# A change to a kernel

A Trainium2 kernel in Tile. Each change is traced through the code before it is run; then its result is given, and at the end why.

## The inputs

From the reference program:

~~~python
D_MODEL = 1024
BATCH = 1
SEQ = 512
DEPTH = 2
GRID_W = 64
CTX_LEN = 256
HEAD_DIM = 64
D_MIX = D_MODEL
RWKV_WIDTH = D_MIX // 4
RWKV_HEADS = RWKV_WIDTH // HEAD_DIM
RWKV_LORA_W = 64
RWKV_LORA_A = 64
RWKV_LORA_G = 128
RWKV_IN = 3 * RWKV_WIDTH + RWKV_LORA_W + RWKV_LORA_A + RWKV_LORA_G
RWKV_SPLITS = (RWKV_WIDTH, 2 * RWKV_WIDTH, 3 * RWKV_WIDTH, 3 * RWKV_WIDTH + RWKV_LORA_W, 3 * RWKV_WIDTH + RWKV_LORA_W + RWKV_LORA_A)
CONV_W = 3
GN_EPS = 64e-5
S5_WIDTH = D_MIX // 4
S5_CH = 16
S5_GROUPS = S5_WIDTH // S5_CH
S5_STATE = 64
ATT_WIDTH = D_MIX - RWKV_WIDTH - S5_WIDTH
ATT_HEADS = ATT_WIDTH // HEAD_DIM
ATT_KV_HEADS = 2
ATT_GQ = ATT_HEADS // ATT_KV_HEADS
WINDOW = 128
ATT_BLOCK = 128
ROPE_BASE = 10000.0
IN_SPLITS = (RWKV_IN, RWKV_IN + S5_WIDTH, RWKV_IN + S5_WIDTH + ATT_WIDTH, RWKV_IN + S5_WIDTH + ATT_WIDTH + ATT_KV_HEADS * HEAD_DIM)
D_IN = IN_SPLITS[-1] + ATT_KV_HEADS * HEAD_DIM
N_GROUPS = 4
EXPERTS_PER_GROUP = 8
TOP_K_EXPERT = 2
N_MOD = 6
~~~

## The kernel

This version passes the check below. Parts that the changes do not touch are left out, as marked.

~~~python
import itertools
import math
from contextlib import ExitStack
import numpy as np
import concourse.bass as bass
import concourse.tile as tile
from concourse import mybir
from concourse.masks import make_identity
F32 = mybir.dt.float32
BF = mybir.dt.bfloat16
I32 = mybir.dt.int32
F32R = mybir.dt.float32r
# ... lines 13 to 17 left out
D = 1024
CT, LT = 256, 512
T = CT + LT
NE, FE = 32, 512
SL = 768
ALPHA = 4.0 ** 0.25
EM05 = math.exp(-0.5)
SEGS = ((0, 256), (256, 512))
class K:
    def __init__(self, tc, a):
        self.tc, self.nc, self.a = tc, tc.nc, a
        self.dr = {}
        self.stream = ('m', 8)
    def dram(self, name, shape, dt=F32):
        if name not in self.dr:
            self.dr[name] = self.nc.dram_tensor(name, shape, dt).ap()
        return self.dr[name]
    def bank(self):
        return self.ps.tile([128, 512], F32, name='b_' + self.stream[0], tag='b_' + self.stream[0], bufs=self.stream[1])
    def pool(self, name, st, **kw):
        return st.enter_context(self.tc.tile_pool(name=name, bufs=1, reuse_waits="tile", **kw))
# ... lines 39 to 57 left out
def rsqrt(k, out, x, eps, p=128):
    nc = k.nc
    n = x.free_size() if hasattr(x, 'free_size') else x.shape[1]
    nc.gpsimd.tensor_scalar(out, x, float(eps), None, op0=ALU.add)
    nc.gpsimd.tensor_tensor(out, out, k.mh[0:p, 0:n], op=ALU.pow)
def mod_c(k):
# ... lines 64 to 77 left out
    for l in range(2):
        bc = k.cp.tile([128, 16], F32, name='bmc%d' % l)
        nc.scalar.dma_start(bc, k.a['b_mod'][l, 0:2048].rearrange("(j p) -> p j", p=128))
        k.cols.append((k.cp.tile([128, 2, 8, 2], F32, name='cols%d' % l), bc))
def mod_unit(k, l, mp, c0, n, bufs=2):
    nc = k.nc
    wt = mp.tile([128, 8, n], F32, name='wmod', bufs=bufs)
# ... lines 85 to 91 stand in the diff
    for kk in range(8):
        g = kk % 4
        nc.tensor.matmul(p[32 * g:32 * g + 32, :], k.cc[:, kk, :], wt[:, kk, :], start=kk < 4, stop=kk >= 4, tile_position=(0, 32 * g))
    r = mp.tile([128, n], F32, name='mres', bufs=bufs)
    nc.scalar.copy(r, p)
# ... lines 97 to 110 left out
def x_tile(k, l, xT, i, x):
# ... lines 112 to 114 left out
    for h in range(2):
# ... lines 116 to 118 left out
        for j in range(4):
            kk = 4 * h + j
# ... lines 121 to 129 left out
    wt, at = None, None
# ... lines 131 to 157 left out
        st = ALU.is_gt if d == 0 else ALU.is_lt
# ... lines 159 to 171 left out
def rwkv_weights(k, l, rp):
    nc, a = k.nc, k.a
    wa = rp.tile([128, 2, 256], F32, name='wa2')
    nc.scalar.dma_start(wa[0:64], a['rwkv_w2'][l].rearrange("d r n -> r d n"))
    nc.scalar.dma_start(wa[64:128], a['rwkv_a2'][l].rearrange("d r n -> r d n"))
    g2 = rp.tile([128, 256], F32, name='g2')
    nc.scalar.dma_start(g2, a['rwkv_g2'][l])
    pb = {}
    for n in ('w0', 'a0'):
        pb[n] = rp.tile([128, 512], F32, name='b_' + n)
        nc.scalar.dma_start(pb[n], row(a['rwkv_' + n][l].rearrange("d n -> (d n)")).to_broadcast([128, 512]))
    for n, w in (('k_k', 256), ('k_a', 256), ('gn_w', 256), ('gn_b', 256)):
        pb[n] = rp.tile([128, w], F32, name='b_' + n)
        nc.scalar.dma_start(pb[n], row(a['rwkv_' + n][l]).to_broadcast([128, w]))
    pb['r_k'] = rp.tile([128, 256], F32, name='b_rk')
# ... lines 187 to 193 left out
def conv_sink(k, P, cv, cvd, m, s, p, n):
# ... lines 195 to 197 left out
    nc.scalar.activation(o[:, :n], p[:, :n], AF.Copy, scale=cv[:, m, 1:2])
    nc.vector.scalar_tensor_tensor(o[:, 1:n], p[:, 0:n - 1], cv[:, m, 0:1], o[:, 1:n], op0=ALU.mult, op1=ALU.add)
    nc.vector.scalar_tensor_tensor(o[:, 0:n - 1], p[:, 1:n], cv[:, m, 2:3], o[:, 0:n - 1], op0=ALU.mult, op1=ALU.add)
    to_tiles(k, cvd, m, c0, n, o)
# ... lines 202 to 212 stand in the diff
    atd = k.dram('atd%d' % l, [12, 128, 2, 256])
    def sigmoid(t):
        A.activation(t, t, AF.Tanh, scale=0.5)
        V.tensor_scalar(t, t, 0.5, 0.5, op0=ALU.mult, op1=ALU.add)
    GM, VT, GL = {}, {}, {}
    SB = 3
    FS, GS = streams
    bon, Ytm = {}, {}
    inv_o = k.dram('inv_out', [96, 64, 64])
    inv_t = k.dram('inv_t', [96, 32, 32])
    batches = (((0, 1, 2), (1, 0, 5)), ((3, 4, 5), (4, 3, 2)))
    slot = {(i, d): 6 * b + 3 * d + j for b in range(2) for d in range(2) for j, i in enumerate(batches[b][d])}
    F = {}
# ... lines 226 to 232 stand in the diff
        if out:
            GL[i] = P.tile([128, 128], F32, name='gl%d' % i)
            A.activation(GL[i], Cv[:, 7, :], AF.Tanh, scale=0.5)
# ... lines 236 to 250 stand in the diff
        o = slice(128 * m0, 512)
        A.copy(rk[:, o], p[:, o])
        r, kt = rk[:, 0:256], rk[:, 256:512]
        p = k.bank()
        for m in range(2):
# ... lines 256 to 266 stand in the diff
        V.tensor_tensor(kk3, kk3, ss[:, :, None].to_broadcast([128, 4, 64]), op=ALU.mult)
        c = k.bank()
        for d in range(2):
            nc.tensor.matmul(c[:, 256 * d:256 * d + 256], k.cum[d], sg[:, 256 * d:256 * d + 256], start=True, stop=True)
        pg = k.bank()
        for d in range(2):
            for q in range(2):
                j = d * 2 + q
                nc.tensor.matmul(pg[:, 2 * j:2 * j + 2], sg[:, 256 * d + 128 * q:256 * d + 128 * q + 128], k.blk, start=True, stop=True)
        gc = P.tile([128, 8], F32, name='gc%d' % i)
        A.activation(gc, pg[:, 0:8], AF.Exp)
# ... lines 278 to 299 stand in the diff
            bon[i] = P.tile([128, 4], F32, name='b4_%d' % i)
            V.tensor_reduce(bon[i], ks.rearrange("p (h n) -> p h n", h=4), axis=AX.X, op=ALU.add)
            V.tensor_tensor(rh, rh, r[:, None, :].to_broadcast([128, 2, 256]), op=ALU.mult)
        kh, bt = kd, av
        V.tensor_tensor(kh, kd, e2, op=ALU.mult)
        G.tensor_tensor(bt, av, e2, op=ALU.mult)
        G.tensor_tensor(bt, bt, kk[:, None, :].to_broadcast([128, 2, 256]), op=ALU.mult)
        for d in range(2):
# ... lines 308 to 310 left out
            nc.sync.dma_start(atd[z, :, 0], at[:, d, :])
        F[i] = at, rh, bt, kh
    def back(i):
        out = emit_ctx or i >= 2
# ... lines 315 to 325 stand in the diff
                    tr(k, p[:, 256 * s + q * 128:256 * s + q * 128 + 128], src[:, d, q * 128:q * 128 + 128])
# ... lines 327 to 340 stand in the diff
                pv = p.rearrange("p (c q s t) -> p c q s t", c=2, q=2, s=2)
                for q in range(2):
                    for cp in range(2):
                        nc.tensor.matmul(pv[:, cp, q, 0:n, :], bk[r_, q, cp].rearrange("p s t -> p (s t)"),
# ... lines 345 to 348 left out
            if out:
                nc.sync.dma_start(rec[z, :, :, 768:1024].rearrange("c p x -> p c x"), sc[:, 1].rearrange("p c h q t -> p c (h q t)"))
            p = k.bank()
            for h in range(4):
# ... lines 353 to 359 stand in the diff
        return bass.AP(tensor=ap.tensor, offset=ap.offset + s0 * 4096 + 2080 * q, ap=[[4096, 24], [64, 32], [1, 32]])
    def inverse(b):
        R = 4
        Bm = Q.tile([112, 32, 32], F32, name='Bm')
# ... lines 364 to 397 left out
    def solve(i, d):
        k.stream = (FS, GS)[d]
# ... lines 400 to 404 left out
        at = Q.tile([128, 2, 256], F32, name='atl', bufs=SB)
        nc.scalar.dma_start(at, atd[z])
        x = Q.tile([128, 4, 64], F32, name='x', bufs=SB)
        for cp in range(2):
            nc.sync.dma_start(x[64 * cp:64 * cp + 64], inv_o[s0 + 4 * cp:s0 + 4 * cp + 4].rearrange("h i t -> i h t"))
        t = Q.tile([128, 8, 32], F32, name='xt', bufs=SB)
# ... lines 411 to 413 left out
        for cp in range(2):
# ... lines 415 to 420 left out
        for cp in range(2):
# ... lines 422 to 429 left out
        W = Q.tile([128, 2, 256], F32, name='W', bufs=1)
        for cp in range(2):
# ... lines 432 to 442 left out
    S = [None, None]
    seen = set()
    def step(n, d):
        c = chain[d][n]
        i, cp = divmod(c, 2)
# ... lines 448 to 454 stand in the diff
        if n:
            k.stream = (FS, GS)[d]
# ... lines 457 to 462 left out
        if n < 11:
            k.stream = (FS, GS)[d]
            p3 = k.bank()
            for h in (0, 2, 1, 3) if d else (1, 3, 0, 2):
                q, hp = divmod(h, 2)
                nc.tensor.matmul(p3[64 * hp:64 * hp + 64, 64 * q:64 * q + 64], kb[:, 64 * h:64 * h + 64], vu[:, 64 * h:64 * h + 64],
# ... lines 469 to 485 stand in the diff
        if emit:
            late.append((n, d, i, cp, R, S0))
    late = []
    def output(n, d, i, cp, R, S0):
        own = slice(64 * cp, 64 * cp + 64)
        vu, rf = R[:, 256:512], R[:, 640:768]
        sc = R[:, 768:1024].rearrange("p (h t) -> p h t", h=4)
        k.stream = (FS, GS)[d]
# ... lines 494 to 505 left out
        if (i, cp) in seen:
            V.tensor_tensor(y[own], p4[own, 0:256], y[own], op=ALU.add)
        else:
            A.copy(y[own], p4[own, 0:256])
            seen.add((i, cp))
# ... lines 511 to 525 stand in the diff
        G.tensor_scalar(vf, vf, 1.0 / 64, 64e-5, op0=ALU.mult, op1=ALU.add)
        G.tensor_tensor(vf, vf, k.mh[:, 0:4 * n], op=ALU.pow)
        for j, i in enumerate(tiles):
            y = Ytm[i]
# ... lines 530 to 536 stand in the diff
            nc.tensor.matmul(p[:, 0:256], GL[i], g2, start=True, stop=True)
            V.tensor_tensor(y, y, p[:, 0:256], op=ALU.mult)
# ... lines 539 to 547 stand in the diff
            output(*late.pop(0))
        if n in groups and (emit_ctx or n > 3):
            finish(groups[n])
    def steps(ns):
        for n in ns:
# ... lines 553 to 557 left out
            new = late[:]
# ... lines 559 to 566 left out
    for j, i in enumerate(ahead):
        if j < 5:
            front(ahead[j + 1])
            fill('front')
        if i == 4:
# ... lines 572 to 577 stand in the diff
    fill('inverse')
    steps((0,))
    solves(0, 2)
    for n in range(1, 12):
        if n == 6:
            solves(1, 0)
        steps((n,))
# ... lines 585 to 590 stand in the diff
    nc = k.nc
    z = zp.tile([128, 3072], F32, name='zinv')
    nc.gpsimd.memset(z, 0.0)
    nc.sync.dma_start(k.dram('inv_out', [96, 64, 64]).rearrange("a i t -> (a i t)").rearrange("(p x) -> p x", p=128), z)
# ... lines 595 to 601 left out
def attn_consts(k):
# ... lines 603 to 606 left out
    for n, op in (('bl', ALU.is_lt), ('br', ALU.is_gt)):
# ... lines 608 to 617 stand in the diff
    vt = P.tile([128, 6, 128], F32, name='vta')
    for q in range(0, 6, 3):
        vT = P.tile([128, 384], F32, name='vT', tag='qr', bufs=1)
        A.dma_start(vT, kvd[:, 1, 128 * q:128 * q + 384])
# ... lines 622 to 625 left out
    def rope(x, turned, i, n):
        rp = P.tile([128, 2, 128], F32, name='rope', bufs=1)
        A.dma_start(rp, k.a['rope'][:, :, 128 * i:128 * i + 128].rearrange("s p t -> p s t"))
        sh = [128, n, 128]
        G.tensor_tensor(turned, turned, rp[:, 1:2, :].to_broadcast(sh), op=ALU.mult)
        V.tensor_tensor(x, x, rp[:, 0:1, :].to_broadcast(sh), op=ALU.mult)
        V.tensor_tensor(x, x, turned, op=ALU.add)
    kd = P.tile([128, 2, T], F32, name='kd')
# ... lines 634 to 654 left out
    def scores(u):
# ... lines 656 to 658 left out
        mx = P.tile([128, 2, 2], F32, name='mx', bufs=3)
# ... lines 660 to 689 left out
        s2 = P.tile([128, 2, 2], F32, name='s2', bufs=3)
# ... lines 691 to 714 left out
    def values(u):
# ... lines 716 to 724 left out
                                 PT[v, c // 2][:, 256 * (c % 2):256 * (c % 2) + 256], start=c == 0, stop=c == nk - 1)
# ... lines 726 to 731 stand in the diff
        if i > 0:
            keys.append((i + 1, 0))
        if i < 3:
            keys.append((i + 3, 1))
# ... lines 736 to 754 left out
    V = k.nc.vector
# ... lines 756 to 759 left out
    V.tensor_scalar(t, r, 1.4426950408889634, MAGIC, op0=ALU.mult, op1=ALU.add)
# ... lines 761 to 763 left out
    V.tensor_scalar(t, t, 127.0, 8388608.0, op0=ALU.add, op1=ALU.mult)
# ... lines 765 to 767 left out
    V.tensor_scalar(p, r, cs[7], cs[6], op0=ALU.mult, op1=ALU.add)
    for j in range(5, -1, -1):
        V.tensor_tensor(p, p, r, op=ALU.mult)
        V.tensor_scalar(p, p, cs[j], None, op0=ALU.add)
    V.tensor_tensor(out, p, i.bitcast(F32), op=ALU.mult)
# ... lines 773 to 779 left out
def s5_params(k, l, P):
    nc, a = k.nc, k.a
    V, A, G = nc.vector, nc.scalar, nc.gpsimd
# ... lines 783 to 794 left out
    def new(n, w=32):
        return P.tile([128, w], F32, name=n)
    def mul(o, x, y):
        V.tensor_tensor(o, x, y, op=ALU.mult)
# ... lines 799 to 802 left out
    V.tensor_scalar(q, r, 0.15915494309189535, MAGIC, op0=ALU.mult, op1=ALU.add)
    V.tensor_scalar(q, q, -MAGIC, None, op0=ALU.add)
    for c in (-6.28125, -1.9340515136718750e-3, -1.2556659146741148e-6):
        V.scalar_tensor_tensor(r, q, c, r, op0=ALU.mult, op1=ALU.add)
# ... lines 807 to 812 left out
    ar, ai = P.tile([128, 9, 32], F32, name='s_ar'), P.tile([128, 9, 32], F32, name='s_ai')
# ... lines 814 to 820 left out
        V.tensor_tensor(o_r, o_r, t, op=ALU.subtract)
        mul(o_i, x_r, y_i)
        mul(t, x_i, y_r)
        V.tensor_tensor(o_i, o_i, t, op=ALU.add)
# ... lines 825 to 846 left out
    V.tensor_tensor(den, den, t, op=ALU.add)
# ... lines 848 to 852 left out
    V.tensor_tensor(cr, cr, t, op=ALU.add)
# ... lines 854 to 856 left out
    V.tensor_tensor(ci, ci, t, op=ALU.subtract)
# ... lines 858 to 866 left out
    C = []
# ... lines 868 to 881 left out
    return dict(ar=ar, ai=ai, ais=ais, rc=rc, rs=rs, m8=m8, cr=cr, cs=cs, B=B, C=C)
def s5_tables(k, l, d, hf, z, P, Kc):
    nc = k.nc
    V, A, G = nc.vector, nc.scalar, nc.gpsimd
# ... lines 886 to 890 left out
    sh = [128, 8, 16]
# ... lines 892 to 894 left out
        V.tensor_tensor(bb[n], bb[n], t, op=ALU.add if n == 0 else ALU.subtract)
# ... lines 896 to 903 left out
    V.tensor_tensor(ep, order(z['ar'])[:, :, :, None].to_broadcast(s4), bb[0][:, :, None, :].to_broadcast(s4), op=ALU.mult)
    V.tensor_tensor(tp, order(z['ais'])[:, :, :, None].to_broadcast(s4), bb[1][:, :, None, :].to_broadcast(s4), op=ALU.mult)
    G.tensor_tensor(ep, ep, tp, op=ALU.add)
# ... lines 907 to 921 left out
    V.tensor_tensor(l1, pw(z['ar'], 0, 9)[:, :, :, None].to_broadcast(s9), c1[:, :, None, :].to_broadcast(s9), op=ALU.mult)
    V.tensor_tensor(t9, pw(z['ai'], 0, 9)[:, :, :, None].to_broadcast(s9), c2[:, :, None, :].to_broadcast(s9), op=ALU.mult)
    G.tensor_tensor(l1, l1, t9, op=ALU.add)
# ... lines 925 to 937 left out
    C = P.tile([128, 8, 96], F32, name='s_C', bufs=2)
    S = P.tile([128, 8, 96], F32, name='s_S', bufs=2)
# ... lines 940 to 945 left out
        sh = [128, 8, e]
        pc, pS = z['rc'][:, b, gd, None].to_broadcast(sh), z['rs'][:, b, gd, None].to_broadcast(sh)
        t1, t2 = C[:, :, n:n + e], S[:, :, n:n + e]
# ... lines 949 to 952 left out
        V.tensor_tensor(t1, t1, x, op=ALU.subtract)
        G.tensor_tensor(t2, S[:, :, 0:e], pc, op=ALU.mult)
        G.tensor_tensor(y, C[:, :, 0:e], pS, op=ALU.mult)
        G.tensor_tensor(t2, t2, y, op=ALU.add)
# ... lines 957 to 963 left out
def s5(k, l, P, uF, yd):
    nc, a = k.nc, k.a
    V, A, G = nc.vector, nc.scalar, nc.gpsimd
# ... lines 967 to 986 left out
def s5_half(k, l, hf, P, z, uF, zT):
    nc, a = k.nc, k.a
    V, A, G = nc.vector, nc.scalar, nc.gpsimd
# ... lines 990 to 1006 left out
    py = [k.bank() for _ in range(2)]
# ... lines 1008 to 1024 left out
        G.tensor_tensor(E, E, E2, op=ALU.add)
# ... lines 1026 to 1042 left out
    M = P.tile([128, 8, 128], F32, name='s_M', bufs=1)
# ... lines 1044 to 1050 left out
    for t0 in (0, 4):
# ... lines 1052 to 1055 left out
def brow(k, P, name, src, n=D, bufs=1):
    t = P.tile([128, n], F32, name=name, bufs=bufs)
    k.nc.scalar.dma_start(t, row(src).to_broadcast([128, n]))
    return t
def layer_norm(k, P, t, g, b):
    nc = k.nc
    st = P.tile([128, 2, 6], F32, name='ln_st', bufs=2)
    mv = P.tile([128, 2], F32, name='ln_mv', bufs=2)
    sb = P.tile([128, 2], F32, name='ln_sb', bufs=2)
    for h in range(2):
        nc.vector.bn_stats(st[:, h, :], t[:, 512 * h:512 * h + 512])
    nc.vector.bn_aggr(mv, st)
    rsqrt(k, sb[:, 0:1], mv[:, 1:2], 1e-5)
    nc.vector.tensor_scalar(sb[:, 1:2], mv[:, 0:1], sb[:, 0:1], -1.0, op0=ALU.mult, op1=ALU.mult)
    nc.scalar.activation(t, t, AF.Identity, bias=sb[:, 1:2], scale=sb[:, 0:1])
# ... lines 1071 to 1078 stand in the diff
        nc.scalar.dma_start(self.wr[:, :, 0:4], a['router_group_w'][l].rearrange("(p k) f -> p k f", k=8))
        nc.scalar.dma_start(self.wr[:, :, 4:36], a['router_expert_w'][l].rearrange("(p k) f -> p k f", k=8))
        self.br = P.tile([128, 36], F32, name='r_br')
        nc.scalar.dma_start(self.br[:, 0:4], row(a['router_group_b'][l]).to_broadcast([128, 4]))
        nc.scalar.dma_start(self.br[:, 4:36], row(a['router_expert_b'][l]).to_broadcast([128, 32]))
        self.w = k.cp.tile([128, 2, NT], F32, name='w12_%d' % l)
        self.base = k.eb
        self.scat = []
    def new(self, n, s, dt=F32, bufs=2):
        return self.P.tile(s, dt, name='r_' + n, bufs=bufs)
    def first_of(self, out, val, mx, rev, tmp, n):
        V = self.k.nc.vector
        V.scalar_tensor_tensor(tmp, val, mx, rev, op0=ALU.is_equal, op1=ALU.mult)
        m = self.new('fo%d' % n, [128, 1])
        V.tensor_reduce(m, tmp, axis=AX.X, op=ALU.max)
        V.tensor_scalar(out, tmp, m, None, op0=ALU.is_equal)
    def tile(self, t, hT):
        k, nc, new = self.k, self.k.nc, self.new
        V = nc.vector
        p = k.bank()
        for kk in range(0, 8, 2):
# ... lines 1100 to 1111 left out
        nc.scalar.activation(ge, g, AF.Exp, bias=gm[:, 1:2], accum_out=gs)
# ... lines 1113 to 1118 left out
        V.tensor_reduce(m1, e8, axis=AX.X, op=ALU.max)
# ... lines 1120 to 1122 left out
        V.tensor_reduce(m2, e8b, axis=AX.X, op=ALU.max)
        self.first_of(o[:, 1], e8b, m2, k.rev8, t8, 8)
        w = self.w[:, :, t]
        V.tensor_tensor(d, m2, m1, op=ALU.subtract)
        nc.scalar.activation(d, d, AF.Exp)
        V.scalar_tensor_tensor(den, d, 1.0, gs, op0=ALU.add, op1=ALU.mult)
# ... lines 1129 to 1133 left out
        A = new('A', [128, 32], BF)
# ... lines 1135 to 1138 left out
        rk, tm, pf, pos = new('rk', [128, 32]), new('tm', [128, 2, 32]), new('pf', [128, 2]), new('pos', [128, 2], I32)
# ... lines 1140 to 1144 left out
        V.tensor_reduce(pf, tm, axis=AX.X, op=ALU.add)
        V.tensor_copy(pos, pf)
        for i in range(2):
# ... lines 1148 to 1151 left out
            self.scat.append(s)
    def finish(self):
        k, nc, W = self.k, self.k.nc, self.W
# ... lines 1155 to 1161 stand in the diff
        nov = W.tile([128, 32], I32, name='nov')
        V.tensor_copy(nov, nf)
        nov2 = W.tile([128, 16], I32, name='nov2')
# ... lines 1165 to 1177 stand in the diff
        pi, pv = p[:, 0:16 * NB].rearrange("p (b j) -> p b j", j=16), p[:, 16 * NB:48 * NB].rearrange("p (b e) -> p b e", e=32)
        for o in range(NB):
            tr(k, pi[:, o, :], tg[:, o].rearrange("j h s -> j (h s)"))
        ix = W.tile([128, NB, 16], I32, name='ix')
# ... lines 1182 to 1187 left out
        V.tensor_scalar(ce[0], nf, float(1 - NB), 0.0, op0=ALU.add, op1=ALU.max)
        s, q = 1, 0
        while s < 32:
            V.tensor_copy(ce[1 - q][:, 0:s], ce[q][:, 0:s])
# ... lines 1192 to 1198 stand in the diff
        V.tensor_tensor(lv, lv, ce[:, None, :].to_broadcast([128, 24, 32]), op=ALU.mult)
        V.tensor_reduce(li[:, 1], lv, axis=AX.X, op=ALU.max)
        V.tensor_tensor(li[:, 1], k.cnt, li[:, 1], op=ALU.subtract)
        V.tensor_scalar(li[:, 1], li[:, 1], float(NB), 64.0, op0=ALU.add, op1=ALU.mult)
        V.scalar_tensor_tensor(li[:, 1], li[:, 0], float(SL), li[:, 1], op0=ALU.mult, op1=ALU.add)
        V.tensor_copy(li[:, 2], ce[:, 31:32].to_broadcast([128, 24]))
        V.tensor_scalar(li[:, 0], li[:, 0], 31.0, None, op0=ALU.min)
        V.tensor_scalar(li[:, 1], li[:, 1], float(NE * SL - 64), None, op0=ALU.min)
# ... lines 1207 to 1265 stand in the diff
    k.sel2 = c.tile([128, 36], F32, name='sel2')
# ... lines 1267 to 1274 left out
    k.cnt = iota('cnt', [128, 24], F32, [[1, 24]], 0, 0)
# ... lines 1276 to 1283 left out
def empty_table(k, l, P):
    nc = k.nc
    big = P.tile([128, 384], I32, name='big')
# ... lines 1287 to 1296 left out
        for kk in range(4):
# ... lines 1298 to 1304 left out
        for kk in range(8):
# ... lines 1306 to 1318 left out
    py = k.bank()
# ... lines 1320 to 1328 left out
    def __init__(self, k, l, P, n):
        a = k.a
        self.k, self.pools, self.n, self.ws = k, [(P, n)], 0, {}
        self.src = [(a['expert_w_gate'][l], {'k': 8}, FE), (a['expert_w_up'][l], {'k': 8}, FE), (a['expert_w_down'][l], {'p': 128}, D)]
    def tile(self):
        i = self.n % sum(n for _, n in self.pools)
        self.n += 1
        for q, (P, n) in enumerate(self.pools):
            if i < n:
                return P.tile([128, 4096], F32, name='w%d' % q, bufs=n)
            i -= n
# ... lines 1340 to 1345 left out
    def get(self, e):
        w = self.ws.setdefault(e, [])
        while len(w) < 3:
            w.append(self.fetch(e, len(w)))
        return w
def experts(k, l, M, wts, rt, hd, yb, NTOK):
# ... lines 1352 to 1375 left out
    for e in range(NE + 1):
# ... lines 1377 to 1389 left out
        for b in range(1, NB):
            with tc.If(n > b - 1):
                x2 = tokens_T(k, M, xo[c // 2 % 2][b - 1][64 * (c % 2):64 * (c % 2) + 64])
# ... lines 1393 to 1396 left out
    with tc.For_i(0, m, 1) as i:
# ... lines 1398 to 1400 left out
        ti = M.tile([128, 2], I32, name='rti')
# ... lines 1402 to 1408 left out
        x2 = tokens_T(k, M, xg[0][0:64])
        ffn_down(k, M, ffn_up(k, M, x2, w[0], w[1]), w[2], di, yb)
def combine(k, l, P, w, yb, x1, put):
    nc, a = k.nc, k.a
    yf = yb.rearrange("(r h) d -> r (h d)", h=2)
    mr = k.dram('modrow%d' % l, [2, 4, 1024])
    g, b = brow(k, P, 'l2g', a['ln2_g'][l]), brow(k, P, 'l2b', a['ln2_b'][l])
    gts = {}
    t0 = 0 if l == 0 else 2
    for i in range(t0, 6):
# ... lines 1419 to 1426 left out
        nc.scalar.activation(u, u, AF.Copy, scale=w[:, 0, t:t + 1])
        nc.vector.scalar_tensor_tensor(u, v, w[:, 1, t:t + 1], u, op0=ALU.mult, op1=ALU.add)
        nc.gpsimd.tensor_tensor(u, u, gts[s], op=ALU.mult)
# ... lines 1430 to 1436 stand in the diff
    with ExitStack() as st:
        S = k.pool('s5', st)
        W = k.pool('win', st)
# ... lines 1440 to 1452 left out
                to_tiles(k, dr['qd'], m - 10, c0, n, o, nc.scalar)
# ... lines 1454 to 1456 left out
        k.stream = ('m', 3)
        proj(k, l, W, xT, sink, (8, 9))
        k.stream = ('s', 5)
        s5(k, l, S, uF, dr['yd'])
        k.stream = ('m', 3)
        proj(k, l, W, xT, sink, (10, 11, 0, 1, 2, 3, 4, 5, 6, 7, 12, 13, 14, 15))
    return dr
def trunk(tc, a, out):
    k = K(tc, a)
    nc = k.nc
    with ExitStack() as st:
        k.cp = k.pool('c', st)
# ... lines 1469 to 1473 left out
        def psum(s):
            k.ps = k.pool('ps', s, space=PSUM)
        def x_in(i):
            return a['ctx'][0, 128 * i:128 * i + 128] if i < 2 else a['x'][0, 128 * i - CT:128 * i - CT + 128]
        x2 = k.dram('x2', [T, D])
        sX = ExitStack()
        X = k.pool('xt', sX)
        xT = X.tile([128, 8, T], F32, name='xT')
        with ExitStack() as s1:
# ... lines 1483 to 1485 left out
            with ExitStack() as s2:
                mp = k.pool('mod', s2)
# ... lines 1488 to 1497 left out
        for l in range(2):
            NTOK = T if l == 0 else LT
            hd, yb, x1 = k.dram('hd%d' % l, [NTOK, D]), k.dram('yb%d' % l, [3072, 512]), k.dram('x1_%d' % l, [NTOK, D])
            with ExitStack() as s1:
                psum(s1)
                dr = input_side(k, l, X, xT)
            sX.close()
            with ExitStack() as s1:
                psum(s1)
                RW = k.pool('rw', s1)
                pb, wa, g2 = rwkv_weights(k, l, RW)
# ... lines 1509 to 1539 stand in the diff
                X = k.pool('xt', sX)
# ... lines 1541 to 1570 left out
~~~

## The check

Each version is built for the chip and then run in the instruction-level simulator with its race detector on. The run must end, and the outputs must be finite and agree with the reference within bounds. A version can fail by a data race, a semaphore race, a deadlock, NaN or inf, wrong values, a read of memory that it has not written, or a refusal by the build. The simulator fills memory that was never written with NaN and refuses most reads of bytes that still belong to an earlier tile. Tile gives a tile its slot at its first write; tiles of one tag take their slots in the order in which the code first writes them, while other ready work may be reordered; a deadlock over slots is found when the kernel is built. The race detector takes semaphore waits and drains, with what follows from them, as order. Queue order serves between TensorE's matmuls and transposes, except in the row-tile case below; on another engine it does not order a compute instruction's write after an earlier compute instruction's read, whatever the distance. It also counts as data races, when nothing orders them, two engines on one PSUM bank and 32-partition quadrant, reads included; two matmuls from different row tiles of one tiling mode into one bank and quadrant; and two Pool instructions in which different Q7 cores both read or both write the same 16 partitions, the cores being counted from each operand's start partition. A wait on an engine's compute instruction covers its earlier compute instructions. Most reads of SBUF or PSUM bytes last written under another tensor's name are refused, padding included.

## Change 1, to the kernel above

~~~diff
--- before.py
+++ after.py
@@ -85,7 +85,7 @@
     nc.sync.dma_start(wt, k.a['w_mod'][l].rearrange("(p k) n -> p k n", k=8)[:, :, c0:c0 + n])
     v, f = c0 // 1024, c0 % 512
     if v >= 2 and f == 0:
-        k.mrow = mp.tile([2, 512], F32, name='mrow', bufs=bufs)
+        k.mrow = mp.tile([2, 512], F32, name='mrow', bufs=1)
         nc.scalar.dma_start(k.mrow, row(k.a['b_mod'][l, c0:c0 + 512]).to_broadcast([2, 512]))
     b = k.bank()
     p = b[:, 0:n]
@@ -202,11 +202,14 @@
 def to_tiles(k, d, m, c0, n, o, eng=None):
     i = c0 // 128
     (eng or k.nc.sync).dma_start(d[i:i + n // 128, :, m, :].rearrange("i p t -> p i t"), o[:, :n].rearrange("p (i t) -> p i t", t=128))
-def rwkv(k, l, st, cvd, pb, wa, g2, yd, streams, fill=lambda at: None):
+def rwkv(k, l, st, cvd, pb, wa, g2, ys, streams, fill):
     nc, tc = k.nc, k.tc
     emit_ctx = l == 0
     P = k.pool('rwA', st)
-    Q = k.pool('rwB', st)
+    sS, sF = ExitStack(), ExitStack()
+    Q = k.pool('rwS', sS, side='right')
+    Fp = k.pool('rwF', sF)
+    Rp = None
     V, G, A = nc.vector, nc.gpsimd, nc.scalar
     rec = k.dram('rec%d' % l, [12, 2, 128, 1024])
     sca = k.dram('sca%d' % l, [12, 8, 128, 64])
@@ -226,7 +229,7 @@
     def front(i):
         out = emit_ctx or i >= 2
         k.stream = FS
-        Cv = Q.tile([128, 8, 128], F32, name='cvt', tag='cvt', bufs=3)
+        Cv = Fp.tile([128, 8, 128], F32, name='cvt', bufs=3)
         m0, m1 = (0, 8) if out else (2, 7)
         nc.sync.dma_start(Cv[:, m0:m1, :], cvd[i, :, m0:m1, :])
         A.activation(Cv[0:64, 6, :], Cv[0:64, 6, :], AF.Tanh)
@@ -236,15 +239,15 @@
             V.tensor_scalar(GL[i], GL[i], 0.5, 0.5, op0=ALU.mult, op1=ALU.add)
         p = k.bank()
         nc.tensor.matmul(p, Cv[0:64, 6, :], wa[0:64].rearrange("r d n -> r (d n)"), start=True, stop=True)
-        sg = Q.tile([128, 512], F32, name='sg', bufs=2)
+        sg = Fp.tile([128, 512], F32, name='sg', bufs=2)
         V.tensor_tensor(sg, p, pb['w0'], op=ALU.add)
         sigmoid(sg)
         p = k.bank()
         nc.tensor.matmul(p, Cv[64:128, 6, :], wa[64:128].rearrange("r d n -> r (d n)"), start=True, stop=True)
-        av = Q.tile([128, 2, 256], F32, name='av', bufs=3)
+        av = Fp.tile([128, 2, 256], F32, name='av', bufs=3)
         V.tensor_tensor(av.rearrange("p d n -> p (d n)"), p, pb['a0'], op=ALU.add)
         sigmoid(av)
-        rk = Q.tile([128, 512], F32, name='rk', bufs=2)
+        rk = Fp.tile([128, 512], F32, name='rk', bufs=2)
         p = k.bank()
         for m in range(m0, 4):
             tr(k, p[:, m * 128:m * 128 + 128], Cv[:, m, :])
@@ -256,11 +259,11 @@
             tr(k, p[:, m * 128:m * 128 + 128], Cv[:, 4 + m, :])
         VT[i] = P.tile([128, 256], F32, name='vt%d' % i)
         A.copy(VT[i], p[:, 0:256])
-        kk = Q.tile([128, 256], F32, name='kk', bufs=2)
-        sq = Q.tile([128, 256], F32, name='sq', bufs=1)
+        kk = Fp.tile([128, 256], F32, name='kk', bufs=2)
+        sq = Fp.tile([128, 256], F32, name='sq', bufs=1)
         G.tensor_tensor(kk, kt, pb['k_k'], op=ALU.mult)
         G.tensor_tensor(sq, kk, kk, op=ALU.mult)
-        ss = Q.tile([128, 4], F32, name='ss', bufs=2)
+        ss = Fp.tile([128, 4], F32, name='ss', bufs=2)
         V.tensor_reduce(ss, sq.rearrange("p (h n) -> p h n", h=4), axis=AX.X, op=ALU.add)
         rsqrt(k, ss, ss, 1e-12)
         kk3 = kk.rearrange("p (h n) -> p h n", h=4)
@@ -278,22 +281,22 @@
         gm = P.tile([128, 8, 2], F32, name='gm%d' % i)
         G.tensor_tensor(gm, gc[:, :, None].to_broadcast([128, 8, 2]), k.hpm[:, None, :].to_broadcast([128, 8, 2]), op=ALU.mult)
         GM[i] = (gc, gm)
-        kd = Q.tile([128, 2, 256], F32, name='kd', bufs=3)
+        kd = Fp.tile([128, 2, 256], F32, name='kd', bufs=3)
         V.scalar_tensor_tensor(kd, av, -1.0, pb['k_a'][:, None, :].to_broadcast([128, 2, 256]), op0=ALU.add, op1=ALU.mult)
         V.scalar_tensor_tensor(kd, kd, 1.0, kt[:, None, :].to_broadcast([128, 2, 256]), op0=ALU.add, op1=ALU.mult)
         cm = c.rearrange("p (d n) -> p d n", d=2)
-        at = Q.tile([128, 2, 256], F32, name='e1', bufs=3)
-        e2 = Q.tile([128, 2, 256], F32, name='e2')
+        at = Fp.tile([128, 2, 256], F32, name='e1', bufs=3)
+        e2 = Fp.tile([128, 2, 256], F32, name='e2')
         V.scalar_tensor_tensor(at, sg.rearrange("p (d n) -> p d n", d=2), EM05, cm, op0=ALU.mult, op1=ALU.add)
         A.activation(at, at, AF.Exp)
         A.activation(e2, cm, AF.Exp, scale=-1.0)
         rh = None
         if out:
-            rh = Q.tile([128, 2, 256], F32, name='e3', bufs=3)
+            rh = Fp.tile([128, 2, 256], F32, name='e3', bufs=3)
             A.activation(rh, cm, AF.Exp)
         V.tensor_tensor(at, at, kk[:, None, :].to_broadcast([128, 2, 256]), op=ALU.mult)
         if out:
-            ks = Q.tile([128, 256], F32, name='ks', tag='sq', bufs=1)
+            ks = Fp.tile([128, 256], F32, name='ks', tag='sq', bufs=1)
             G.tensor_tensor(ks, kd[:, 0], kd[:, 1], op=ALU.add)
             G.tensor_tensor(ks, ks, pb['r_k'], op=ALU.mult)
             G.tensor_tensor(ks, ks, r, op=ALU.mult)
@@ -315,11 +318,11 @@
         k.stream = GS
         at, rh, bt, kh = F.pop(i)
         n = 2 if out else 1
-        vv = Q.tile([64, 2, 256], F32, name='vv', bufs=2)
+        vv = Fp.tile([64, 2, 256], F32, name='vv', bufs=2)
         nc.scalar.dma_start(vv, rec[slot[i, 0], :, 0:64, 256:512].rearrange("c t x -> t c x"))
         for d in range(2):
             z = slot[i, d]
-            ar = Q.tile([128, 2, 2, 2, 64], F32, name='ar', bufs=2)
+            ar = Fp.tile([128, 2, 2, 2, 64], F32, name='ar', bufs=2)
             p = k.bank()
             for s, src in ((0, at), (1, rh))[0:n]:
                 for q in range(2):
@@ -327,14 +330,14 @@
                 A.copy(ar[:, s].rearrange("p c q t -> p q c t"), p[:, 256 * s:256 * s + 256].rearrange("p (q c t) -> p q c t", q=2, c=2))
             if out:
                 nc.scalar.dma_start(rec[z, :, :, 640:768].rearrange("c p x -> p c x"), ar[:, 1].rearrange("p c q t -> p c (q t)"))
-            bk = Q.tile([128, 2, 2, 2, 64], F32, name='bk', bufs=2)
+            bk = Fp.tile([128, 2, 2, 2, 64], F32, name='bk', bufs=2)
             p = k.bank()
             for s, src in ((0, bt), (1, kh)):
                 for q in range(2):
                     tr(k, p[:, 256 * s + q * 128:256 * s + q * 128 + 128], src[:, d, q * 128:q * 128 + 128])
                 pv = p[:, 256 * s:256 * s + 256].rearrange("p (q c t) -> p q c t", q=2, c=2)
                 A.copy(bk[:, :, :, 1 - s, :], pv)
-            sc = Q.tile([128, 2, 2, 2, 2, 64], F32, name='sc', tag='sc', bufs=3)
+            sc = Fp.tile([128, 2, 2, 2, 2, 64], F32, name='sc', bufs=3)
             for hp in range(2):
                 r_ = slice(64 * hp, 64 * hp + 64)
                 p = k.bank()
@@ -353,7 +356,7 @@
                 q, hp = divmod(h, 2)
                 for cp in range(2):
                     nc.tensor.matmul(p[64 * cp:64 * cp + 64, 64 * h:64 * h + 64], sc[0:64, 0, cp, hp, q, :], vv[:, cp, 64 * h:64 * h + 64], start=True, stop=True)
-            r1 = Q.tile([128, 256], F32, name='r1', bufs=2)
+            r1 = Fp.tile([128, 256], F32, name='r1', bufs=2)
             A.copy(r1, p[:, 0:256])
             nc.scalar.dma_start(atd[z, :, 1], r1)
     def dblk(ap, s0, q):
@@ -448,7 +451,7 @@
         lo = slice(64, 128)
         emit = emit_ctx or i >= 2
         S0 = S[d]
-        R = Q.tile([128, 1024], F32, name='rec', tag=('cvt', 'sc')[d], bufs=3)
+        R = Rp.tile([128, 1024], F32, name='rec%d' % d, bufs=3)
         f = 1024 if emit else 640
         nc.sync.dma_start(R[:, 0:f], rec[slot[i, d], cp, :, 0:f])
         kb, vu, xa = R[:, 0:256], R[:, 256:512], R[:, 512:640]
@@ -469,17 +472,17 @@
                                  start=True, stop=True)
             yield
             gc, gm = GM[i]
-            t = Q.tile([128, 2, 64], F32, name='st%d' % d, bufs=2)
+            t = Rp.tile([128, 2, 64], F32, name='st%d' % d, bufs=2)
             pv = p3[:, 0:128].rearrange("p (q v) -> p q v", q=2)
             if n:
                 V.tensor_tensor(t, pv, S0[1], op=ALU.add)
             else:
                 V.tensor_copy(t, pv)
             yield
-            sb = Q.tile([128, 2, 2, 64], F32, name='sb%d' % d, bufs=3)
+            sb = Rp.tile([128, 2, 2, 64], F32, name='sb%d' % d, bufs=3)
             g = gm.rearrange("p (e q c) h -> p e q c h", e=2, q=2)[:, d, :, cp, :]
             V.tensor_tensor(sb, t[:, :, None, :].to_broadcast([128, 2, 2, 64]), g[:, :, :, None].to_broadcast([128, 2, 2, 64]), op=ALU.mult)
-            sn = Q.tile([128, 2, 64], F32, name='sn%d' % d, bufs=2)
+            sn = Rp.tile([128, 2, 64], F32, name='sn%d' % d, bufs=2)
             g = gc.rearrange("p (e q c) -> p e q c", e=2, q=2)[:, d, :, cp]
             G.tensor_tensor(sn, t, g[:, :, None].to_broadcast([128, 2, 64]), op=ALU.mult)
             S[d] = (sb, sn)
@@ -511,15 +514,15 @@
     def finish(tiles):
         k.stream = FS
         n = len(tiles)
-        mv = Q.tile([128, n, 4], F32, name='gmv', bufs=2)
-        vv = Q.tile([128, n, 4], F32, name='gvv', bufs=2)
+        mv = Rp.tile([128, n, 4], F32, name='gmv', bufs=2)
+        vv = Rp.tile([128, n, 4], F32, name='gvv', bufs=2)
         h4 = lambda z: z.rearrange("p (h n) -> p h n", h=4)
         for j, i in enumerate(tiles):
             y = Ytm[i]
             V.tensor_reduce(mv[:, j], h4(y), axis=AX.X, op=ALU.add)
             V.tensor_scalar(mv[:, j], mv[:, j], 1.0 / 64, None, op0=ALU.mult)
             V.tensor_tensor(h4(y), h4(y), mv[:, j, :, None].to_broadcast([128, 4, 64]), op=ALU.subtract)
-            s2 = Q.tile([128, 256], F32, name='sq', bufs=1)
+            s2 = Rp.tile([128, 256], F32, name='sq', bufs=1)
             G.tensor_tensor(s2, y, y, op=ALU.mult)
             V.tensor_reduce(vv[:, j], h4(s2), axis=AX.X, op=ALU.add)
         vf = vv.rearrange("p a h -> p (a h)")
@@ -530,7 +533,7 @@
             V.tensor_tensor(h4(y), h4(y), vv[:, j, :, None].to_broadcast([128, 4, 64]), op=ALU.mult)
             G.tensor_tensor(y, y, pb['gn_w'], op=ALU.mult)
             G.tensor_tensor(y, y, pb['gn_b'], op=ALU.add)
-            s2 = Q.tile([128, 256], F32, name='sq', bufs=1)
+            s2 = Rp.tile([128, 256], F32, name='sq', bufs=1)
             V.tensor_tensor(h4(s2), h4(VT[i]), bon[i][:, :, None].to_broadcast([128, 4, 64]), op=ALU.mult)
             G.tensor_tensor(y, y, s2, op=ALU.add)
             p = k.bank()
@@ -539,9 +542,8 @@
             p = k.bank()
             for m in range(2):
                 tr(k, p[:, 128 * m:128 * m + 128], y[:, 128 * m:128 * m + 128])
-            o = Q.tile([128, 256], F32, name='yo', bufs=1)
-            A.copy(o, p[:, 0:256])
-            nc.scalar.dma_start(yd[i, :, 0:2, :], o.rearrange("p (m t) -> p m t", m=2))
+            ys[i] = Rp.tile([128, 2, 128], F32, name='yo', bufs=4)
+            A.copy(ys[i], p[:, 0:256].rearrange("p (m t) -> p m t", m=2))
     groups = {3: (0, 1), 9: (3, 4), 11: (2, 5)}
     def outputs(n):
         while late:
@@ -572,6 +574,8 @@
             inverse(0)
         back(i)
         fill('back')
+    sF.close()
+    Rp = k.pool('rwR', st)
     solves(0, 0)
     solves(0, 1)
     inverse(1)
@@ -585,6 +589,8 @@
         fill('step')
         if n in (6, 7):
             solves(1, n - 5)
+        if n == 7:
+            sS.close()
     outputs(11)
     fill('end')
 def zero_inv(k, zp):
@@ -608,10 +614,9 @@
         m = c.tile([128, 128], BF, name=n)
         nc.vector.tensor_scalar(m, k.jp, 0.0, -1e30, op0=op, op1=ALU.mult)
         k.band.append(m)
-def attention(k, l, st, qd, kvd, yd):
+def attention(k, l, P, qd, kvd, yd, done):
     nc = k.nc
     V, A, G = nc.vector, nc.scalar, nc.gpsimd
-    P = k.pool('att', st)
     emit_ctx = l == 0
     sink = P.tile([128, 8], F32, name='sink')
     A.dma_start(sink, row(k.a['attn_sink'][l]).to_broadcast([128, 8]))
@@ -726,6 +731,7 @@
         A.copy(ob.rearrange("p (e r t) -> p e r t", e=2, r=2)[:, :, r, :], o[:, 0:256].rearrange("p (e t) -> p e t", e=2))
         if r:
             nc.scalar.dma_start(yd[q, :, 4:8, :], ob.rearrange("p (g t) -> p g t", g=4))
+            done.add(q)
     tiles = [(q, [(0, None), (1, None)]) for q in range(2)] if emit_ctx else []
     for i in range(4):
         keys = [(0, None), (1, None)]
@@ -1071,8 +1077,8 @@
     nc.vector.tensor_tensor(t, t, g, op=ALU.mult)
     nc.gpsimd.tensor_tensor(t, t, b, op=ALU.add)
 class Route:
-    def __init__(self, k, l, P, W, NT):
-        nc, a, self.k, self.l, self.P, self.W = k.nc, k.a, k, l, P, W
+    def __init__(self, k, l, P, NT):
+        nc, a, self.k, self.l, self.P, self.W = k.nc, k.a, k, l, P, k.cp
         self.tab = k.dram('tab%d' % l, [NE * SL, 2], I32)
         self.wr = P.tile([128, 8, 64], F32, name='wr')
         nc.vector.memset(self.wr, 0.0)
@@ -1155,7 +1161,9 @@
         V = nc.vector
         def new(n, s):
             return self.new(n, s, bufs=1)
-        cnt, tv, nf = new('cnt', [128, 32]), new('tv', [128, 32, 11]), new('nf', [128, 32])
+        def big(n, s, dt=F32):
+            return self.P.tile(s, dt, name='f_' + n, tag=n[0], bufs=2 if n[0] == 't' else 1)
+        cnt, tv, nf = new('cnt', [128, 32]), big('hv', [128, 32, 11]), new('nf', [128, 32])
         V.tensor_tensor(cnt, self.base, k.eb, op=ALU.subtract)
         V.tensor_tensor(tv, cnt[:, :, None].to_broadcast([128, 32, 11]), k.thr[:, None, :].to_broadcast([128, 32, 11]), op=ALU.is_gt)
         V.tensor_reduce(nf, tv, axis=AX.X, op=ALU.add)
@@ -1165,13 +1173,13 @@
         np2 = new('np2', [128, 16])
         V.tensor_reduce(np2, nf.rearrange("p (j h) -> p j h", h=2), axis=AX.X, op=ALU.max)
         V.tensor_copy(nov2, np2)
-        ti = self.P.tile([32, NB * 64, 2], I32, name='ti')
+        ti = big('ti', [32, NB * 64, 2], I32)
         nc.sync.dma_start(ti, self.tab.rearrange("(e s) o -> e s o", e=32)[:, 0:NB * 64, :])
-        t2 = self.P.tile([16, 2, NB * 64, 2], I32, name='ti2')
+        t2 = big('t2', [16, 2, NB * 64, 2], I32)
         nc.scalar.dma_start(t2, self.tab.rearrange("(j h s) o -> j h s o", j=16, h=2)[:, :, 0:NB * 64, :])
-        tg = self.P.tile([16, NB, 2, 64], F32, name='tg')
+        tg = big('qg', [16, NB, 2, 64])
         V.tensor_copy(tg, t2[:, :, :, 0].rearrange("j h (b s) -> j b h s", b=NB))
-        tf = self.P.tile([32, NB, 2, 64], F32, name='tf')
+        tf = new('tf', [32, NB, 2, 64])
         for h in range(2):
             nc.gpsimd.tensor_scalar(tf[:, :, h, :], ti[:, :, 1].rearrange("e (b s) -> e b s", b=NB), 2.0, float(h), op0=ALU.mult, op1=ALU.add)
         p = k.bank()
@@ -1192,7 +1200,7 @@
             V.tensor_tensor(ce[1 - q][:, s:32], ce[q][:, s:32], ce[q][:, 0:32 - s], op=ALU.add)
             s, q = 2 * s, 1 - q
         ce = ce[q]
-        lv, li = new('lv', [128, 24, 32]), new('li', [128, 3, 24])
+        lv, li = big('hl', [128, 24, 32]), new('li', [128, 3, 24])
         G = nc.gpsimd
         V.tensor_tensor(lv, ce[:, None, :].to_broadcast([128, 24, 32]), k.cnt[:, :, None].to_broadcast([128, 24, 32]), op=ALU.is_le)
         V.tensor_reduce(li[:, 0], lv, axis=AX.X, op=ALU.add)
@@ -1207,59 +1215,109 @@
         rest = W.tile([128, 3, 24], I32, name='rest')
         V.tensor_copy(rest, li)
         self.nov, self.nov2, self.rest, self.ix, self.dx = nov, nov2, rest, ix, dx
-def mix_out(k, l, P, rt, yd, x_src, x1, hd):
+def mixing(k, l, sO, sR, before, yd, ys, x_src, x1, hd, NTOK):
     nc, a = k.nc, k.a
-    wo = P.tile([128, 8, D], F32, name='wo')
+    V, G, A = nc.vector, nc.gpsimd, nc.scalar
     w = a['w_out'][l]
-    nc.sync.dma_start(wo[:, 0:4, :], w[0:512].rearrange("(k p) n -> p k n", p=128))
+    mr = k.dram('modrow%d' % l, [2, 4, 1024])
+    qd = k.dram('mixq%d' % l, [6, 128, D])
+    t0 = 6 - NTOK // 128
+    O = k.pool('out', sO)
+    wo = O.tile([128, 6, D], F32, name='wo6')
+    nc.sync.dma_start(wo[:, 0:2, :], w[256:512].rearrange("(k p) n -> p k n", p=128))
     for v in range(2):
-        nc.sync.dma_start(wo[64 * v:64 * v + 64, 4:8, :], w[512 + 256 * v:768 + 256 * v].rearrange("(g p) n -> p g n", p=64))
-    mr = k.dram('modrow%d' % l, [2, 4, 1024])
-    g, b = brow(k, P, 'l1g', a['ln1_g'][l]), brow(k, P, 'l1b', a['ln1_b'][l])
-    rows, mm = {}, {}
-    t0 = 0 if l == 0 else 2
-    def product(i):
-        y = P.tile([128, 8, 128], F32, name='yt', bufs=2)
-        nc.scalar.dma_start(y, yd[i])
-        k.stream = ('m', 4)
-        mm[i] = ps = [k.bank(), k.bank()]
-        for kt in range(8):
+        nc.sync.dma_start(wo[64 * v:64 * v + 64, 2:6, :], w[512 + 256 * v:768 + 256 * v].rearrange("(g p) n -> p g n", p=64))
+    gt = {}
+    def gate(P, s):
+        if gt.get('at') != (P, s):
+            gt['at'] = P, s
+            gt['t'] = brow(k, P, 'gt', mr[s, 0])
+        return gt['t']
+    for i in range(t0, 6):
+        before(i)
+        g = gate(O, 1 if i < 2 else 0)
+        y = O.tile([128, 6, 128], F32, name='yt', bufs=2)
+        nc.sync.dma_start(y, yd[i, :, 2:8])
+        x = O.tile([128, D], F32, name='xq', bufs=1)
+        nc.sync.dma_start(x, x_src(i))
+        ps = [k.bank(), k.bank()]
+        for kt in range(6):
             for h in range(2):
-                nc.tensor.matmul(ps[h], y[:, kt, :], wo[:, kt, 512 * h:512 * h + 512], start=kt == 0, stop=kt == 7)
-    def rest(i):
-        s = 1 if i < 2 else 0
-        if s not in rows:
-            rows[s] = [brow(k, P, 'm%d' % j, mr[s, j]) for j in range(3)]
-        gt, sh, sc = rows[s]
-        xt = P.tile([128, D], F32, name='xt', bufs=1)
-        nc.scalar.dma_start(xt, x_src(i))
-        t = P.tile([128, D], F32, name='mx', bufs=2)
+                nc.tensor.matmul(ps[h], y[:, kt, :], wo[:, kt, 512 * h:512 * h + 512], start=kt == 0, stop=kt == 5)
         for h in range(2):
             c = slice(512 * h, 512 * h + 512)
-            nc.vector.tensor_tensor(t[:, c], mm[i][h], gt[:, c], op=ALU.mult)
-        nc.vector.scalar_tensor_tensor(t, xt, ALPHA, t, op0=ALU.mult, op1=ALU.add)
-        layer_norm(k, P, t, g, b)
+            o = O.tile([128, 512], F32, name='oq', bufs=2)
+            V.tensor_tensor(o, ps[h], g[:, c], op=ALU.mult)
+            V.scalar_tensor_tensor(x[:, c], x[:, c], ALPHA, o, op0=ALU.mult, op1=ALU.add)
+        A.dma_start(qd[i], x)
+        yield 0
+    before()
+    P = k.pool('mix', sR, side='right')
+    rt = Route(k, l, P, NTOK // 128)
+    w2 = P.tile([128, 2, D], F32, name='wo2')
+    nc.sync.dma_start(w2, w[0:256].rearrange("(k p) n -> p k n", p=128))
+    lg, lb = brow(k, P, 'l1g', a['ln1_g'][l]), brow(k, P, 'l1b', a['ln1_b'][l])
+    rows = {}
+    def hrows(s):
+        if rows.get('s') != s:
+            hg, hb = brow(k, P, 'hg', mr[s, 2]), brow(k, P, 'hb', mr[s, 1])
+            t = P.tile([128, D], F32, name='h', bufs=1)
+            G.tensor_tensor(t, hg, lb, op=ALU.mult)
+            G.tensor_tensor(hb, hb, t, op=ALU.add)
+            G.tensor_tensor(hg, hg, lg, op=ALU.mult)
+            rows.update(s=s, hg=hg, hb=hb)
+        return rows['hg'], rows['hb']
+    def norm(i):
+        s = 1 if i < 2 else 0
+        g = gate(P, s)
+        hg, hb = hrows(s)
+        q = P.tile([128, D], F32, name='q', bufs=1)
+        nc.sync.dma_start(q, qd[i])
+        y = ys[i]
+        ps = [k.bank(), k.bank()]
+        for h in range(2):
+            for kt in range(2):
+                nc.tensor.matmul(ps[h], y[:, kt, :], w2[:, kt, 512 * h:512 * h + 512], start=kt == 0, stop=kt == 1)
+        t = P.tile([128, D], F32, name='t', bufs=2)
+        st = P.tile([128, 2, 6], F32, name='ln_st', bufs=2)
+        mv = P.tile([128, 2], F32, name='ln_mv', bufs=2)
+        sb = P.tile([128, 2], F32, name='ln_sb', bufs=2)
+        for h in range(2):
+            c = slice(512 * h, 512 * h + 512)
+            V.tensor_tensor(t[:, c], ps[h], g[:, c], op=ALU.mult)
+            V.tensor_tensor(t[:, c], t[:, c], q[:, c], op=ALU.add)
+            V.bn_stats(st[:, h, :], t[:, c])
+        V.bn_aggr(mv, st)
+        rsqrt(k, sb[:, 0:1], mv[:, 1:2], 1e-5)
+        V.tensor_scalar(sb[:, 1:2], mv[:, 0:1], sb[:, 0:1], -1.0, op0=ALU.mult, op1=ALU.mult)
+        A.activation(t, t, AF.Identity, bias=sb[:, 1:2], scale=sb[:, 0:1])
         r = slice(128 * (i - t0), 128 * (i - t0) + 128)
-        nc.scalar.dma_start(x1[r], t)
-        h = P.tile([128, D], F32, name='hh', bufs=2)
-        nc.gpsimd.tensor_tensor(h, t, sc, op=ALU.mult)
-        nc.vector.tensor_tensor(h, h, sh, op=ALU.add)
-        nc.scalar.dma_start(hd[r], h)
+        h = P.tile([128, D], F32, name='h', bufs=1)
+        V.tensor_tensor(h, t, hg, op=ALU.mult)
+        V.tensor_tensor(h, h, hb, op=ALU.add)
+        nc.sync.dma_start(hd[r], h)
+        G.tensor_tensor(t, t, lg, op=ALU.mult)
+        G.tensor_tensor(t, t, lb, op=ALU.add)
+        A.dma_start(x1[r], t)
+        return h
+    def route(i, h):
         hv = h.rearrange("t (p k) -> t k p", k=8)
         hT = P.tile([128, 8, 128], F32, name='hT', bufs=1)
-        k.stream = ('r', 4)
         for q in range(2):
             p = k.bank()
             for kk in range(4):
                 tr(k, p[:, 128 * kk:128 * kk + 128], hv[:, 4 * q + kk, :])
-            (nc.scalar.copy if q else nc.vector.tensor_copy)(hT[:, 4 * q:4 * q + 4, :], p.rearrange("p (k t) -> p k t", k=4))
+            (A.copy if q else V.tensor_copy)(hT[:, 4 * q:4 * q + 4, :], p.rearrange("p (k t) -> p k t", k=4))
         rt.tile(i - t0, hT)
-    product(t0)
-    for i in range(t0, 6):
-        if i < 5:
-            product(i + 1)
-        rest(i)
+    left = list(range(t0, 6))
+    while left:
+        i = next((i for i in ys if i in left), None)
+        if i is not None:
+            left.remove(i)
+            route(i, norm(i))
+        yield 6 - t0 - len(left)
     rt.finish()
+    yield rt
 NB = 3
 def moe_consts(k):
     nc, c = k.nc, k.cp
@@ -1430,7 +1488,7 @@
         nc.vector.scalar_tensor_tensor(u, x, ALPHA, u, op0=ALU.mult, op1=ALU.add)
         layer_norm(k, P, u, g, b)
         put(i, u)
-FILL = ({'front': (1, 2), 'back': (1, 2), 'inverse': (2, 3), 'step': (1, 2)}, {'front': (1, 0), 'back': (1, 0), 'inverse': (2, 2), 'step': (1, 3)})
+FILL = ({'front': ((1, 2, 0),), 'back': ((1, 2, 0),), 'inverse': ((2, 3, 0),), 'step': ((2, 2, 0),) * 5 + ((0, 0, 2),)}, {'front': ((1, 0, 0),), 'back': ((1, 0, 0),), 'inverse': ((2, 8, 0),), 'step': ((1, 4, 0),) * 6 + ((0, 0, 1),)})
 def input_side(k, l, XT, xT):
     nc = k.nc
     dr = {n: k.dram(n + str(l), s) for n, s in (('cvd', [6, 128, 8, 128]), ('qd', [6, 128, 4, 128]), ('kvd', [128, 2, T]), ('yd', [6, 128, 8, 128]))}
@@ -1509,31 +1567,40 @@
                 mp = k.pool('mod', s1)
                 todo = ((0, 2048), (1, 0)) if l == 0 else ((1, 2048),)
                 units = iter([(q, c) for q, c0 in todo for c in range(c0, 6144 if q == l else 2048, 128)])
-                att = attention(k, l, s1, dr['qd'], dr['kvd'], dr['yd'])
+                sA, sC = ExitStack(), ExitStack()
+                ys, done = {}, set()
+                att = attention(k, l, k.pool('att', sA, side='right'), dr['qd'], dr['kvd'], dr['yd'], done)
+                def before(i=None):
+                    for _ in iter(lambda: i in done or next(att, True), True):
+                        pass
+                    if i is None:
+                        sA.close()
+                mixes = mixing(k, l, s1, sC, before, dr['yd'], ys, x_in if l == 0 else (lambda i: x2[128 * i:128 * i + 128]), x1, hd, NTOK)
+                calls = {}
                 def fill(at):
                     k.stream = ('a', 4)
-                    n, m = FILL[l].get(at, (99, 99))
+                    u = FILL[l].get(at, ((99, 99, 0),))
+                    j = calls[at] = calls.get(at, -1) + 1
+                    n, m, x = u[min(j, len(u) - 1)]
                     for _ in itertools.islice(att, n):
                         pass
                     for q, c0 in itertools.islice(units, m):
                         mod_unit(k, q, mp, c0, 128)
-                rwkv(k, l, s1, dr['cvd'], pb, wa, g2, dr['yd'], (('f', 2), ('g', 2)), fill)
+                    for _ in itertools.islice(mixes, x):
+                        pass
+                rwkv(k, l, s1, dr['cvd'], pb, wa, g2, ys, (('f', 2), ('g', 2)), fill)
+                *_, rt = mixes
+            sC.close()
             with ExitStack() as s1:
-                WL = k.pool('lay', s1)
                 W1 = k.pool('w1', s1)
                 wts = Weights(k, l, W1, 6)
-                with ExitStack() as s2:
-                    psum(s2)
-                    P = k.pool('mix', s2)
-                    rt = Route(k, l, P, WL, NTOK // 128)
-                    mix_out(k, l, P, rt, dr['yd'], x_in if l == 0 else (lambda i: x2[128 * i:128 * i + 128]), x1, hd)
                 for e in range(2):
                     wts.get(e)
                 with ExitStack() as s2:
                     psum(s2)
                     k.stream = ('m', 8)
                     M = k.pool('moe', s2)
-                    wts.pools.append((M, 3))
+                    wts.pools.append((k.pool('w2', s2, side='right'), 3))
                     experts(k, l, M, wts, rt, hd, yb, NTOK)
             if l == 0:
                 sX = ExitStack()
~~~

### Trace

1. The hunks in order:
- `mod_unit`: `mrow` goes from 2 buffers to 1.
- `rwkv` head: pool `rwB` becomes `rwS` (right, `sS`), `rwF` (left, `sF`) and a later `rwR`; argument `yd` becomes dict `ys`.
- `front` and `back`: tiles move to `Fp`. `step` and `finish`: tiles move to `Rp`. `rec` gets its own tags `rec0`, `rec1`.
- `finish` tail: `yo` has 4 buffers and stays in SBUF.
- Tail of `rwkv`: `sF.close()`, `Rp` opened, `sS.close()` at n == 7.
- `attention`: pool passed in; `done.add(q)`.
- `Route`: `W` is now `k.cp`; `finish` uses tags `h`, `t`, `q` through `big`.
- `mix_out` becomes generator `mixing`, with pools `out` and `mix`, DRAM `mixq`.
- `FILL` and trunk: three counts per call, `mixes` driven by `fill`; `w2` weights on the right.

2. Does `mrow` with one slot hold its readers? A new one is made only at c0 % 512 == 0, and the four 128-wide units that use it are traced before the next. Layer 0 goes on to (1, 0..2047), where v < 2 makes none. The next DMA into the slot waits for the traced readers.

3. Is pool nesting a stack on each side? Left: `rw`, `mod`, `rwA`, `rwF`. `sF.close()` comes after the last `back`, when `rwF` is on top; `rwR` then goes on, and later `out`, both in s1. Right: `att`, then `rwS`. `rwS` must close before `att`, and both before `mix`. This hangs on the trip at which `mixing` reaches `before()`.

4. Layer 0 by hand. `fill('step')` runs once per n in 1..11. j = 0..4 (n = 1..5) gives (2,2,0); from j = 5 (n = 6) it gives (0,0,2). n = 6: tiles 0, 1; n = 7: tiles 2, 3, then `solves(1, 2)`, then `sS.close()`; n = 8: tiles 4, 5. n = 9: the seventh `next` runs `before()`, which does `sA.close()`, then opens `mix`. `rwS` was closed two trips earlier. Layer 1: j = 0..5 (n = 1..6) have x = 0; n = 7..10 take tiles 2..5, and n = 11 reaches `before()`. The order holds in both layers.

5. Does anything use `Q` after n == 7? Every printed `Q.tile` left is in `inverse` and `solve`; the last `solves` call stands just above the close. Printed allocations of `step` and `finish` are all `Rp`. Lines 457–462 and 494–505 are left out, so their allocations cannot be read. `Rp` is rebound in the enclosing function before the first step, so the inner functions see the pool, not None.

6. `yo` slots, layer 0: `finish` writes tiles in the order 0, 1, 3, 4, 2, 5 with four slots. Tiles 2 and 5 need the slots of 0 and 1. Group 3 is long finished by n = 9, where the two trips are `norm(0)` and `norm(1)`, whose matmuls are the readers. Group 11 is finished at `outputs(11)`, after them in the trace. In layer 1 only 3, 4, 2, 5 are written: four slots for four tiles. No tile waits for a later reader.

7. Are the modulation rows written before `gate` and `hrows` read them? Layer 0: five front fills at 2, six back fills at 2, inverse 3, five steps at 2: 35 units, at least 32, by n = 5. Layer 1: inverse 8 plus six steps at 4 makes 32 by n = 6, and `mixing` starts at n = 7. All four rows of `modrow` are traced as written first.

8. Is `yd` written before `y` is read? `before(i)` runs until `i in done`; `done.add(q)` follows the DMA of `yd[q, :, 4:8, :]`. Slices 2:4 come from `s5` in `input_side`. Slice 0:2 is no longer written and no longer read, since `yd[i, :, 2:8]` skips it. The sentinel loop stops early only if `att` yields a value equal to True; its yields are not printed.

9. Arithmetic. `wo6` slots 0:2 hold w[256:512] against `yd` 2:4, slots 2:6 the attention rows against 4:8; `w2` holds w[0:256] against `ys`. `q` = ALPHA·x + g·ps, and `norm` adds g·(the other product): the old sum. `h` = n·(lg·sc) + (lb·sc + sh), with `mr[s, 2]` as sc and `mr[s, 1]` as sh, equal to (n·lg + lb)·sc + sh. `hg` is used in `t` before it is multiplied by lg. Tiles now reach `rt.tile` as 0, 1, 3, 4, 2, 5, which permutes positions inside an expert; index i − t0 still picks the columns of `w`. Whether lines left out in `Route.tile` depend on order is not visible.

10. PSUM: tags f 2, g 2, a 4 make eight banks. `fill` sets `('a', 4)`, and `mixing` runs only inside `fill` or just after `fill('end')`. A product holds two banks and reads both before the yield. Groups h = 0 and h = 1 are in separate banks, so one `start` cannot clear the other's bits, as the Trainium skill's page on PSUM describes for a shared bank. Whether `att` holds banks across a yield lies in left-out lines.

11. Engines: in `mixing`, `G` touches only SBUF tiles (`hg`, `hb`, `t` among them), which keeps to the Trainium skill's rule in the PSUM page that GpSimd cannot reach PSUM. Each VectorE operation on `ps[h]` has a single PSUM input.

12. `big` tags: `hv` and `hl` share `h` (4096 B; need 1408 and 3072); `ti` and `t2` share `t` with two buffers (1536 and 3072); `qg` takes `q`. Buffer counts agree with `norm`'s tiles. `hv` has only its reduction as a printed reader before `hl`. `nov`, `ix`, `rest` in `k.cp` recur in layer 1, after layer 0's experts were traced, and `sC.close()` does not free them.

13. Space: printed `rwR` is 24 + 2 + 6 + 2 + 1 + 4 = 39 KiB, `out` is 24 + 6 + 4 + 4 + 4 = 42, together 81. The old `rwB` had 75 KiB of front and back tiles plus about 12 for steps and finish, beside the solver tiles: 87, so this peak does not grow. `mix` has about 50 KiB of main tiles after `att` and `rwS` are gone. The full total cannot be formed.

14. End: `*_, rt = mixes` runs after `outputs(11)`, when all of `ys` exists, so `left` empties and the last yield is `rt`.

15. No printed line gives a certain fault. The riskiest new access is the reuse of `yo` slots by tiles 2 and 5, closed by `route(i, norm(i))` for tiles 0 and 1 at n = 9; next is the right-side order, closed by `if n == 7: sS.close()`. What is left is in unseen lines and the space total. The version should pass.

Verdict before the run: it passes the check (chance of passing: 75 in 100).

### Result

The version passed the check.

## Why change 1 passed

A near version produced NaN or inf:

~~~text
NonfiniteError: yd0 has 65536 nan elements, 66.66666666666666%
~~~

From that version to this one:

~~~diff
--- before.py
+++ after.py
@@ -615,5 +615,5 @@
         nc.vector.tensor_scalar(m, k.jp, 0.0, -1e30, op0=op, op1=ALU.mult)
         k.band.append(m)
-def attention(k, l, P, qd, kvd, yd):
+def attention(k, l, P, qd, kvd, yd, done):
     nc = k.nc
     V, A, G = nc.vector, nc.scalar, nc.gpsimd
@@ -732,4 +732,5 @@
         if r:
             nc.scalar.dma_start(yd[q, :, 4:8, :], ob.rearrange("p (g t) -> p g t", g=4))
+            done.add(q)
     tiles = [(q, [(0, None), (1, None)]) for q in range(2)] if emit_ctx else []
     for i in range(4):
@@ -1234,4 +1235,5 @@
         return gt['t']
     for i in range(t0, 6):
+        before(i)
         g = gate(O, 1 if i < 2 else 0)
         y = O.tile([128, 6, 128], F32, name='yt', bufs=2)
@@ -1567,10 +1569,11 @@
                 units = iter([(q, c) for q, c0 in todo for c in range(c0, 6144 if q == l else 2048, 128)])
                 sA, sC = ExitStack(), ExitStack()
-                ys = {}
-                att = attention(k, l, k.pool('att', sA, side='right'), dr['qd'], dr['kvd'], dr['yd'])
-                def before():
-                    for _ in att:
+                ys, done = {}, set()
+                att = attention(k, l, k.pool('att', sA, side='right'), dr['qd'], dr['kvd'], dr['yd'], done)
+                def before(i=None):
+                    for _ in iter(lambda: i in done or next(att, True), True):
                         pass
-                    sA.close()
+                    if i is None:
+                        sA.close()
                 mixes = mixing(k, l, s1, sC, before, dr['yd'], ys, x_in if l == 0 else (lambda i: x2[128 * i:128 * i + 128]), x1, hd, NTOK)
                 calls = {}
~~~

The place that could most easily have broken is the read `nc.sync.dma_start(y, yd[i, :, 2:8])` in `mixing`, which runs while `attention` is still a half-consumed generator. The first number of each triple in `FILL` advances it by a fixed count, which does not promise for every tile i that its part of `yd` has been traced. `before(i)` keeps it right: it runs `next(att, True)` until `i in done`, and `done.add(q)` stands just after the DMA that writes `yd[q, :, 4:8, :]`. A read traced after that write waits for it; a read traced before it is ordered ahead of the write.

The near version lacks `before(i)` and `done`, and exhausts `att` only after all six products. Its message fits one such read. The `y` tile takes 128 × 6 × 128 = 98304 elements, and slots 4:8 are 128 × 4 × 128 = 65536, which is 66.67 %. So the attention part of one tile was not yet written when it was read, while slots 2:4 from `s5` were. The message names `yd0` but not the tile. The rule, that DRAM must be written in the trace before it is read, comes from the code and the message. On a chip the read would likely have returned stale bytes (not run).

The trace in hindsight. The forecast was right. Step 8 decided it, naming both `done.add(q)` and the `before(i)` loop. Step 15 ranked the `yo` slots as riskiest, while the near version broke at step 8's read. Step 13's "about 12" recounts to 11 KiB (2 + 6 + 2 + 1, plus 128 bytes), so the old sum is 86, still above 81. The other numbers hold: 35 units, 32 units, 39 and 42 KiB, 50 KiB for `mix`. Steps 5, 8, 9 and 10 left doubts on lines not printed: allocations in `step` and `output`, what `att` yields, order in `Route.tile`, banks held across a yield. The pass settles these for the simulator, with the unformed space total of step 13.

To carry over. When work becomes a generator advanced by fixed counts, check that the write of the very tile that each consumer of its DRAM output reads is traced before that read, either because the counts already pass it or because the consumer first drives it there, and not only at its end later on.
